# A change to a kernel

A Trainium2 kernel in raw Bass. Each change is traced through the code before it is run; then its result is given, and at the end why.

## The inputs

From the reference program:

~~~python
D_MODEL = 1024
BATCH = 1
SEQ = 256
DEPTH = 1
DELTA_HEAD_DIM = 128
DELTA_WIDTH = D_MODEL // 2
N_DELTA_HEADS = DELTA_WIDTH // DELTA_HEAD_DIM
SHORT_CONV = 5
CHUNK = 64
POOL_WINDOWS = (2, 4, 8, 16)
N_POOL_GROUPS = len(POOL_WINDOWS)
POOL_WIDTH = D_MODEL - DELTA_WIDTH
POOL_GROUP_DIM = POOL_WIDTH // N_POOL_GROUPS
MIX_WIDTH = DELTA_WIDTH + POOL_WIDTH
IN_COLS = 4 * DELTA_WIDTH + 4 * N_DELTA_HEADS + POOL_WIDTH
N_EXPERTS = 16
EC_CAPACITY = 2
EXPERT_FF = 2 * D_MODEL
RMS_EPS = 1e-6
D_MIX = D_MODEL
A_HEADS = 8
A_HEAD_DIM = 64
A_WIDTH = A_HEADS * A_HEAD_DIM
IDX_HEADS = 8
IDX_DIM = 32
TOPK_MAX = 256
B_HEADS = 4
B_KEY_DIM = 64
B_VAL_DIM = 128
B_WIDTH = B_HEADS * B_VAL_DIM
B_KEY_WIDTH = B_HEADS * B_KEY_DIM
GATE_RANK = 16
GATE_NORMALIZER = 16.0
N_BUCKETS = 32
MAX_DISTANCE = 128
D_FF = ((8 * D_MODEL + 3 * 256 - 1) // (3 * 256)) * 256
EPS = 1e-6
NEG = -1e30
D_IN = sum(SPLIT_SIZES)
_drawn_inputs = setup_inputs
def setup_inputs(seed=0):
    out = dict(first_inputs(seed))
    for name, value in second_inputs(seed + 1).items():
        if name != "x":
            out[name + "_2"] = value
    return out
def setup_inputs(seed=0):
    import zlib
    import numpy as np
    out = dict(_drawn_inputs(seed))
    spreads = {}
    factors = {'head_norm_w': 3.006,
     'b_gate_2': 8.0,
     'gla_norm_2': 6.703,
     'norm_ffn_2': 3.933,
     'norm_final_2': 8.042,
     'rel_bias_2': 5.717}
    for name, (base, spread) in spreads.items():
        noise = np.random.default_rng([zlib.crc32(name.encode()), seed]).standard_normal(out[name].shape)
        drawn = base * np.exp(spread * noise) if base else spread * noise
        out[name] = __import__('jax').numpy.asarray(drawn.astype(out[name].dtype))
    for name, factor in factors.items():
        out[name] = (out[name] * factor).astype(out[name].dtype)
    return out
~~~

## The kernel

This version passes the check below. Parts that the changes do not touch are left out, as marked.

~~~python
from contextlib import ExitStack
import math
import numpy as np
import concourse.bass as bass
from concourse import mybir
P = 128
T = 256
TT = T // P
D = 1024
DK = D // P
EPS = 1e-6
H = 4
# ... lines 13 to 21 left out
SLOT = 4096
# ... lines 23 to 26 left out
IDX_DIM = 32
# ... lines 28 to 73 left out
    half = n_buckets // 2
# ... lines 75 to 89 left out
VEC_ROWS = (("norm_mix_w", 8), ("norm_ffn_w", 8), ("norm_mix_2", 8), ("norm_final_w", 8), ("norm_ffn_2", 8), ("pool_scale", 4),
# ... lines 91 to 102 left out
XT = {'x': 0, 'h1': 4, 'x2': 8, 'x3': 12}
# ... lines 104 to 107 left out
PIECES = {'x': 0, 'mix1': 4, 'x2': 8, 'mix2': 12, 'x3': 16, 'h': 20}
# ... lines 109 to 111 left out
def build(nc, io, out):
# ... lines 113 to 120 left out
    with ctx:
        def sb(name, shape, dt=F32):
            return ctx.enter_context(nc.sbuf_tensor(name, shape, dt))
        def sb_r(name, shape):
            with nc.sbuf_tensor(name + "_r", shape, F32R) as rounded:
                pass
            return sb(name, shape), rounded
        with ExitStack() as slots:
            ring_r = [slots.enter_context(nc.sbuf_tensor(f"slot_r{s}", [P, SLOT], F32R)) for s in range(RING)]
        ring = sb("ring", [P, RING, SLOT])
        hres = sb("hres", [P, TT, D])
# ... lines 132 to 138 stand in the diff
        work0, work0_r = sb_r("work0", [P, 12 * W5])
        vrow = sb("vrow", [N_VEC, P])
        vecT = sb("vecT", [P, N_VEC])
        wab = sb("wab", [P, DK, 4 * H])
        cols = sb("cols", [P, 330])
        bank = [ctx.enter_context(nc.psum_tensor(f"bank{i}", [P, 512], F32)) for i in range(8)]
# ... lines 145 to 147 left out
        ident, ones = const("ident"), const("ones")
# ... lines 149 to 168 left out
        def sems(names):
            S.update((n, ctx.enter_context(nc.semaphore(n))) for n in names.split())
        S = Signals()
        sems("dve_chain act_chain pool_chain")
        sems("sumsq_ready root_ready rms_ready normed_ready xT_out chan_ready")
        sems("x_in cst_in vec_in gpar_in wab_in pool_in")
# ... lines 175 to 198 left out
        def work(i):
            return work0[:, W5 * i:W5 * (i + 1)] if i < 12 else ring[:, 5, W5 * (i - 12):W5 * (i - 11)]
# ... lines 201 to 205 left out
        sems("vrow_T vec_ready")
        sems("kqv_proj ab_proj u_proj z_proj tap_ready ab_used u_evac z_ready rs_bc_out rs_bc_ready")
        sems("conv_done conv_act sq_ready sumsq_out norm_sqrt norm_ready beta_ready soft_act kq_out kq_ready")
        sems("pool_diff pool_out poolT_ready")
        sems("tokT_out tok_ready vtok_ready graw_ready gcol_out gexp_in gexp_ready gcols_ready state_ready")
        sems("gbc_out dec_sub dec_exp nt_ready qkT_ready pool_scaled sd_ready qs_out os_ready")
        sems("lt_ready p1_out p1_copied x_out x_ready u_out uw_out u_ready uw_ready")
        sems("w_out_done vnew_ready sp_out o_out o_used filled og_ready odT_out odT_ready mix_out h1_ready")
# ... lines 214 to 303 left out
        def mix1_pe(pe):
# ... lines 305 to 376 left out
            def out_part(t, half, first):
                b, tok = 2 + 2 * t + half, slice(t * P, (t + 1) * P)
                w_ = unit_parts(pe, N_FIRST + half + (0 if first else 2), 4)
# ... lines 380 to 401 left out
        def mix1_act(act):
            act.wait_ge(S.conv_act, 6)
            for t in range(TT):
                act.wait_ge(S.tokT_out, t + 1)
                act.activation(ktok[:, t], heads(bank[(5, 6)[t]][:, :]), ACT.Copy).then_inc(S.tok_ready, 1)
            for t in range(TT):
                act.wait_ge(S.kq_out, t + 1)
                act.activation(kqs[t], bank[KQB[t]][:, :], ACT.Copy).then_inc(S.kq_ready, 1)
# ... lines 410 to 428 left out
            for li in range(1, len(LEVELS)):
                for i in range(4):
                    act.wait_ge(S.p1_out, 4 * li + i + 1)
                    act.activation(p1m(i), bank[2 * i][:, 0:W2], ACT.Copy).then_inc(S.p1_copied, 1)
                if li == 1:
                    for i in range(2):
                        act.activation(mh1[:, 4 + 2 * i:6 + 2 * i], poolT[:, 2 * i:2 * i + 2], ACT.Copy).then_inc(S.a_hi, 1)
                if li in (2, 3):
                    split_high(act, N_FIRST + li)
            for r in range(2):
                for q in range(2):
                    act.wait_ge(S.uw_out, 2 * r + q + 1)
                    for c in range(2):
                        act.activation(heads(wide(q, WT))[:, :, c * CHUNK:(c + 1) * CHUNK], heads(bank[4 * q + c][:, 0:W2]),
                                       ACT.Copy).then_inc(S.uw_ready, 1)
                for q in range(2):
                    step, t = 2 * r + q, tile_of(r, q)
                    if step == 0:
                        act.wait_ge(S.o_out, 1)
                        act.activation(oacc[:, t], bank[6][:, :], ACT.Copy).then_inc(S.o_used, 1)
# ... lines 449 to 468 left out
            for i in range(2):
                act.wait_ge(S.odT_ready, i + 1)
                act.activation(mh1[:, 2 * i:2 * i + 2], qk[:, 0, 2 * i:2 * i + 2], ACT.Copy).then_inc(S.a_hi, 1)
            act.activation(idle_r, cst[:, 0:W5], ACT.Copy).then_inc(S.filled, 1)
# ... lines 473 to 513 left out
        def mix1_dve(dve, link):
# ... lines 515 to 581 left out
            def add_output(step):
# ... lines 583 to 596 left out
                dve.tensor_tensor(o, o, bank[OB[step]][:, :], ALU.add).then_inc(S.o_used, 1)
# ... lines 598 to 623 left out
            for i, t in enumerate((1, 0)):
# ... lines 625 to 628 left out
                dve.scalar_tensor_tensor(oss[:, t], oss[:, t], 1.0 / DH, epsq[:, t], ALU.mult, ALU.add).then_inc(S.sumsq_ready, 1)
# ... lines 630 to 643 left out
            for t in range(TT):
                for half in range(2):
                    dve.wait_ge(S.mix_out, 2 * t + half + 2)
                    part = hres[:, t, half * W5:(half + 1) * W5]
                    dve.tensor_tensor(part, part, bank[2 + 2 * t + half][:, :], ALU.add).then_inc(S.h1_ready, 1)
# ... lines 649 to 655 left out
        sems("route_out lmax_ready prob_exp prob_ready")
        sems("spread_ready sel_ready idx_cols_ready")
# ... lines 658 to 681 left out
        sems("silu_ready h_ready hTm_out hTm_ready y_ready selT_ready scat_out scat_added")
        sems("small_in gather_out xg_ready slot_used gcols_now")
# ... lines 684 to 733 left out
        def index_columns(pe):
            pe.wait_ge(S.spread_ready, 2)
            pe.matmul(bank[5][:, 0:E], cols4, ident[0:E, 0:E], start=True, stop=True).then_inc(S.route_out, 1)
# ... lines 737 to 748 left out
        def route_act(act):
            for t in range(TT):
                act.wait_ge(S.h1_ready, 2 * t + 2)
                act.activation(work0[:, 0:2 * W5], hres[:, t], ACT.Square, accum_out=ss[:, t:t + 1]).then_inc(S.sumsq_ready, 1)
                act.wait_ge(S.sumsq_ready, SUMSQ["h1"] + t + 1)
                act.activation(ss[:, t:t + 1], ss[:, t:t + 1], ACT.Sqrt, bias=eps, scale=1.0 / D).then_inc(S.root_ready, 1)
# ... lines 755 to 763 left out
            for t in range(TT):
                act.activation(tokm[:, t], hres[:, t], ACT.Copy, scale=rs[:, t:t + 1]).then_inc(S.normed_ready, 1)
        def route_dve(dve, link):
# ... lines 767 to 806 left out
            dve.tensor_scalar(cols4.rearrange("p (a c) -> p a c", a=4), sorted_.unsqueeze(1).to_broadcast([E, 4, CAP]), -1.0, None,
                              ALU.add).then_inc(S.spread_ready, 1)
# ... lines 809 to 844 left out
        def expert_pair(pe, i, last=False):
            pe.wait_ge(S.xg_ready, i + 1)
            for a in range(PAIR):
                for part, b in enumerate((GB, UB2)):
                    for s in range(4):
                        n = SPE * a + 4 * part + s
                        w_ = expert_piece(pe, i, n)
# ... lines 852 to 870 left out
                for s in range(4):
                    n = SPE * a + 8 + s
                    w_ = expert_piece(pe, i, n)
# ... lines 874 to 896 left out
        def expert_pair_act(act, i, last=False):
            for a in range(PAIR):
# ... lines 899 to 901 left out
                act.activation(hT, bank[TB][:, :], ACT.Copy).then_inc(S.hTm_ready, 1)
# ... lines 903 to 912 left out
        def expert_pair_dve(dve, i, last=False):
            for a in range(PAIR):
                dve.tensor_copy(idx_now, idx4[:, bass.ds(PAIR * i + a, 1)]).then_inc(S.gcols_now, 1)
                dve.tensor_copy(gate_now[a].unsqueeze(2), probs[:, :, bass.ds(PAIR * i + a, 1)]).then_inc(S.gcols_now, 1)
# ... lines 917 to 935 left out
        def load_slot(sp, i, n):
# ... lines 937 to 947 left out
            elif isinstance(i, int) and n == ROUTE_PIECE:
                sp.dma_start(tokm[:, :, :].rearrange("p t d -> p (t d)"), piece[:, 1]).then_inc(S.wab_in, 16)
                sp.dma_start(chan[:, :, :].rearrange("p k t -> p (k t)"), piece[:, 0]).then_inc(S.wab_in, 16)
            elif isinstance(i, int) and n == EARLY_PIECE:
                sp.dma_start(early[:, :].rearrange("p (k c) -> p k c", k=rows // P), piece).then_inc(S.small_in, 16)
# ... lines 953 to 972 left out
        def mix1_wout(sp, units):
            mix1_freed = ((S.kqv_proj, 6), (S.u_proj, 1), (S.u_proj, 2), (S.pool_out, 2))
            w_out3 = io["w_out"].rearrange("o (k p) d -> (o p) k d", p=P)
            for n in units:
                sp.wait_ge(*mix1_freed[n])
                load_unit(sp, N_FIRST + n, w_out3[:, (4, 4, 0, 0)[n]:(8, 8, 4, 4)[n], (n % 2) * W5:(n % 2 + 1) * W5], 4)
# ... lines 979 to 986 stand in the diff
        sems("att_out att_ready kdT_out kdtok_ready ob_out st_out st_ready ob_copied ob_ready")
        sems("mixT_out")
        REL = P + T
        COPIES = 16
        rel_rows = nc.dram_tensor("rel_rows", [A_HEADS, COPIES, REL], F32, kind="Internal").ap()
        nf_bc = qk[:, 0].rearrange("p h t -> p (h t)")
# ... lines 993 to 996 left out
        KGW = IDX_DIM + GATE_RANK + IDX_HEADS
# ... lines 998 to 1002 left out
        vb = poolT[:, :, :].rearrange("p a t -> p (a t)").rearrange("p (t c) -> p t c", t=TT)
        og = tokm[:, 0].rearrange("p (t c) -> p t c", t=TT)
# ... lines 1005 to 1007 left out
        repeat = work(7)[0:IDX_DIM, 0:P]
# ... lines 1009 to 1024 left out
        flatc = chan[:, :, :].rearrange("p a t -> p (a t)")
        eb = flatc[:, 0:512].rearrange("p (j t) -> p j t", j=2)
        kdT = flatc[:, 512:1024].rearrange("p (j t) -> p j t", j=2)
        kdtok = flatc[:, 1024:1536].rearrange("p (t c) -> p t c", t=TT)
        stateB = flatc[:, 1536:2048].rearrange("p (j c) -> p j c", j=2)
# ... lines 1030 to 1063 left out
        def split_high(act, n):
            s, count = place(n)
            act.wait_ge(slot_in[s], count)
            act.activation(ring_r[s][:, UNIT:2 * UNIT], ring[:, s, 0:UNIT], ACT.Copy).then_inc(S.w_hi, 1)
# ... lines 1068 to 1103 left out
        def three(pe, out_, a, b, first=True, last=True, apart=False):
            for i, (x_, y_) in enumerate(((a[0], b[0]), (a[0], b[1]), (a[1], b[0]))):
                ins = pe.matmul(out_, x_, y_, start=first and i == 0, stop=last and i == 2,
                                skip_group_check=apart)
            return ins
# ... lines 1109 to 1112 left out
        def rel_pe(pe):
            pe.wait_ge(S.rel_in, 32)
            pe.matmul(bank[1][0:A_HEADS, :], relb, bucket, start=True, stop=True).then_inc(S.relrow_out, 1)
        def rel_loads(act):
            act.dma_start(relb, io["rel_bias_2"]).then_inc(S.rel_in, 16)
            act.dma_start(bucket, cst_in[0:32, where["bucket"][0]:where["bucket"][0] + 2 * T]).then_inc(S.rel_in, 16)
        def rel_rows_out(act):
            act.wait_ge(S.relrow_out, 1)
            act.activation(relrow, bank[1][0:A_HEADS, 0:REL], ACT.Copy, scale=-1.0).then_inc(S.act_chain, 1)
            act.wait_ge(S.act_chain, 3)
            act.dma_start(rel_rows, relrow.unsqueeze(1).to_broadcast([A_HEADS, COPIES, REL])).then_inc(S.relrow_stored, 16)
        def second_small_loads(sp):
            sp.wait_ge(S.slot_used, EARLY_PIECE + 1)
            sp.dma_start(nf_bc, io["norm_final_w"].rearrange("(o d) -> o d", o=1).to_broadcast([P, D])).then_inc(S.small_in, 16)
            sp.dma_start(wgu[IDX_DIM:, :], io["w_gate_up_2"].rearrange("o r c -> (o r) c")).then_inc(S.small_in, 16)
# ... lines 1128 to 1133 left out
        N_FIRST = len(FIRST_COLS)
        SECOND_FIRST = N_FIRST + len(MIX1_SLOTS)
# ... lines 1136 to 1143 left out
        def second_sync(sp):
# ... lines 1145 to 1155 left out
            sp.wait_ge(S.relrow_stored, 16)
# ... lines 1157 to 1165 left out
        def second_pe(pe):
# ... lines 1167 to 1174 left out
            def rows(n, b):
                w_ = unit_parts(pe, SECOND_FIRST + n, DK)
# ... lines 1177 to 1183 left out
            def toks(n, b, t, half):
                w_, tok = unit_parts(pe, SECOND_FIRST + n, DK), slice(t * P, (t + 1) * P)
# ... lines 1186 to 1232 left out
            def attention_out(t, half, i):
                tok = slice(t * P, (t + 1) * P)
                w_ = out_unit(2 * half + i)
# ... lines 1236 to 1249 left out
            def pT_(p):
# ... lines 1251 to 1254 left out
                for i in range(2):
                    for s in range(NS[t] // P):
                        at = i * NS[t] + s * P
                        ins = pe.transpose(bank[4][:, at:at + P], logit[(2 * p + i) % 4][:, s * P:(s + 1) * P], ident)
# ... lines 1259 to 1272 left out
            def gla_out(m):
                q, t, k = m // 8, m // 4 % 2, m % 4
                ins = three(pe, bank[2 * t + q // 2][:, (q % 2) * UC:(q % 2 + 1) * UC],
# ... lines 1276 to 1279 left out
            for k in range(DK):
                ins = three(pe, bank[0][0:KGW, 0:T], (kgw_hi[:, k, :], kgw_lo[:, k, :]), (xh2[:, k, :], xl2[:, k, :]),
                            k == 0, k == DK - 1)
            ins.then_inc(S.proj2_out, 1)
            pe.wait_ge(S.rms_ready, RMS["h2"] + 1)
            for t in range(TT):
                ins = pe.matmul(bank[1][:, t * P:(t + 1) * P], ss2[:, t:t + 1].to_broadcast([P, P]), ident, start=True, stop=True)
# ... lines 1287 to 1293 stand in the diff
                                ident[IDX_DIM:KGW, IDX_DIM + GATE_RANK:KGW], start=True, stop=True)
            ins.then_inc(S.proj2_out, 1)
            pe.wait_ge(S.small_in, 48)
            for j in range(2):
                ins = pe.matmul(bank[3][:, j * T:(j + 1) * T], wgu[IDX_DIM:, j * P:(j + 1) * P], kgw[IDX_DIM:IDX_DIM + GATE_RANK, :],
# ... lines 1299 to 1302 left out
            pe.wait_ge(S.rows2_evac, 3)
# ... lines 1304 to 1319 left out
            pe.wait_ge(S.rows2_evac, 5)
            rows(8, 0)
            gla_step(1)
            pe.wait_ge(S.rows2_evac, 7)
# ... lines 1324 to 1327 left out
            pe.wait_ge(S.rows2_evac, 8)
# ... lines 1329 to 1367 left out
        X3B = (4, 5, 2, 3)
        def x3_transposes(pe, t, pieces):
            for i in pieces:
                if i % 2 == 0:
                    pe.wait_ge(S.h1_ready, 4 + 2 * (1 - t) + i // 2 + 1)
                for k in (2 * i, 2 * i + 1):
                    ins = pe.transpose(bank[X3B[i]][:, (k % 2) * T + t * P:(k % 2) * T + (t + 1) * P],
                                       hres[:, t, k * P:(k + 1) * P], ident)
# ... lines 1376 to 1386 left out
        def second_act(act):
            for i in range(4):
                split_high_part(act, SECOND_FIRST, i)
            upper_parts(act, "x2", "norm_mix_2", X2B, xh2)
            act.wait_ge(slot_in[7], landed(7, "second", 3))
            act.activation(kgw_hi, kgw_w, ACT.Copy).then_inc(S.act_chain, 1)
            split_high(act, SECOND_FIRST + 1)
            act.wait_ge(S.scat_added, 4 * E - 1)
# ... lines 1395 to 1401 stand in the diff
                    .then_inc(S.act_chain, 1)
            act.wait_ge(S.act_chain, 6)
            act.wait_ge(S.sumsq_ready, SUMSQ["h2"] + 2)
            for t in range(TT):
                act.activation(ss2[:, t:t + 1], ss2[:, t:t + 1], ACT.Sqrt, bias=floor2[:, t:t + 1], scale=1.0 / D)\
                    .then_inc(S.root_ready, 1)
            act.activation(ss, ss, ACT.Sqrt, bias=eps, scale=1.0 / D).then_inc(S.root_ready, 1)
            def evac(n, out_, in_, scale=1.0, func=ACT.Copy, signal=True):
                act.wait_ge(S.proj2_out, n)
                ins = act.activation(out_, in_, func, scale=scale)
# ... lines 1412 to 1418 left out
            for t in range(TT):
                act.wait_ge(S.xT_out, XT["x2"] + 4)
                act.activation(hres[:, t], tokm[:, t], ACT.Copy, scale=rs[:, t:t + 1]).then_inc(S.normed_ready, 1)
# ... lines 1422 to 1425 left out
            def relus(t, first):
                act.wait_ge(S.dots_out, first // 4 + 1)
                for i in range(4):
                    if first:
                        act.wait_ge(S.relu_used, i + 1)
                    act.activation(relu[i].rearrange("p (j s) -> p j s", j=2)[:, :, 0:NS[t]], two(4 + i)[:, :, 0:NS[t]],
                                   ACT.Relu, scale=float(IDX_DIM) ** -0.5).then_inc(S.relu_ready, 1)
# ... lines 1433 to 1447 left out
            act.activation(kdtok, bank[6][:, :].rearrange("p (t c) -> p t c", t=TT), ACT.Copy).then_inc(S.kdtok_ready, 1)
# ... lines 1449 to 1451 left out
            def ob_copy(t):
                act.wait_ge(S.ob_out, 2 * t + 2)
                act.activation(ob[:, t], bank[4 + t][:, :], ACT.Copy).then_inc(S.ob_copied, 1)
# ... lines 1455 to 1472 left out
            for i in range(2):
                act.wait_ge(S.mixT_out, i + 1)
                for k in (2 * i, 2 * i + 1):
                    ins = act.activation(mix_hi[:, k], two(3 - 2 * i)[:, k % 2], ACT.Copy, scale=vec("gla_norm_2", k))
# ... lines 1477 to 1482 left out
            def attention_upper(t):
                act.wait_ge(S.pv_out, 4 * (2 - t))
                act.activation(xh2[:, 0:4, t * P:(t + 1) * P], bank[PV_BANK][:, :].rearrange("p (j t) -> p j t", j=4), ACT.Copy)\
                    .then_inc(S.a_hi, 1)
            act.wait_ge(S.relu_used, 8)
            for p in range(len(units) // 2):
# ... lines 1489 to 1494 left out
                act.activation(pT[p % 2][:, 0:2 * NS[t]], bank[4][:, 0:2 * NS[t]], ACT.Copy).then_inc(S.pT_ready, 1)
# ... lines 1496 to 1502 left out
            attention_upper(0)
            split_high(act, FF_FIRST + 2)
        def second_pool(pool, link):
            for i in range(4):
# ... lines 1507 to 1517 stand in the diff
            pool.memset(stateB, 0.0).then_inc(S.st_ready, 1)
            split_low(pool, SECOND_FIRST + 6, False)
            pool.wait_ge(S.gexp2_ready, 3)
            pool.wait_ge(S.rows2_evac, 4)
# ... lines 1522 to 1526 left out
            def biases(us):
                for u in us:
# ... lines 1529 to 1536 left out
                    pool.tensor_tensor(bmask[u % 4][:, 0:NS[t]], bias[t][:, h], addm[t], ALU.add).then_inc(S.biasmask_ready, 1)
# ... lines 1538 to 1547 left out
        def upper_parts(act, name, weight, banks, high):
            for k in range(DK):
                if k % 2 == 0:
                    act.wait_ge(S.xT_out, XT[name] + k // 2 + 1)
                ins = act.activation(high[:, k], bank[banks[k // 2]][:, (k % 2) * T:(k % 2 + 1) * T], ACT.Copy, scale=vec(weight, k))
                if k % 2:
                    ins.then_inc(S.a_hi, 1)
        def lower_parts(dve, piece, weight, banks, high, low, ks=range(DK)):
            for k in ks:
                if k % 2 == 0:
                    dve.wait_ge(S.a_hi, PIECES[piece] + k // 2 + 1)
                ins = dve.scalar_tensor_tensor(low[:, k], bank[banks[k // 2]][:, (k % 2) * T:(k % 2 + 1) * T], vec(weight, k),
                                               high[:, k].bitcast(F32), ALU.mult, ALU.subtract)
                if k % 2:
                    ins.then_inc(S.a_lo, 1)
        def second_dve(dve, link):
# ... lines 1564 to 1566 left out
            dve.tensor_tensor(tokm[:, 1], hres[:, 1], nf_bc, ALU.mult).then_inc(S.sumsq_ready, 1)
# ... lines 1568 to 1572 left out
            dve.tensor_scalar(floor2, ss, EPS / D, EPS * EPS, ALU.mult, ALU.add).then_inc(S.sumsq_ready, 1)
# ... lines 1574 to 1580 left out
            def scaled(n, out_, b, scale=1.0):
                dve.wait_ge(S.proj2_out, n)
                dve.scalar_tensor_tensor(out_, bank[b][:, :].rearrange("p (j t) -> p j t", j=2), scale,
                                         rs2_bc.unsqueeze(1).to_broadcast([P, 2, T]), ALU.mult, ALU.mult).then_inc(S.rows2_evac, 1)
            scaled(1, qiT, 5)
            dve.wait_ge(S.proj2_out, 2)
            dve.tensor_tensor(kgw, bank[0][0:KGW, 0:T], rs2_bc[0:KGW], ALU.mult).then_inc(S.rows2_evac, 1)
# ... lines 1588 to 1595 left out
            def weigh(t, first):
                ns = NS[t]
                acc = bank[2][:, t * P:t * P + ns]
                for i in range(4):
                    dve.wait_ge(S.relu_ready, first + i + 1)
                    for j in range(2):
                        r = relu[i][:, j * T:j * T + ns]
                        w_ = wi[:, t, 4 * j + i:4 * j + i + 1]
# ... lines 1604 to 1631 left out
            dve.wait_ge(S.rows2_evac, 4)
# ... lines 1633 to 1658 left out
            for t in range(TT):
# ... lines 1660 to 1662 left out
                dve.tensor_reduce(obss[:, t], squares.rearrange("p (h d) -> p h d", d=P), AX.X, ALU.add).then_inc(S.sumsq_ready, 1)
            def shifted(p):
# ... lines 1665 to 1667 left out
                for u in (2 * p, 2 * p + 1):
                    t, h = units[u]
                    dve.wait_ge(S.biasmask_ready, u + 1)
                    dve.tensor_tensor_reduce(logit[u % 4][:, 0:NS[t]], qk_place(u), bmask[u % 4][:, 0:NS[t]], 1.0,
                                             -3 * NEG, ALU.add, ALU.min, nmax[:, u % 8:u % 8 + 1]).then_inc(S.logit2_ready, 1)
# ... lines 1673 to 1714 left out
            attention_lower(0)
            split_low(dve, FF_FIRST + 1, True)
            for t in (1, 0):
                for half in range(2):
                    dve.wait_ge(S.mix_out, 5 + 2 * (1 - t) + half + 1)
# ... lines 1720 to 1734 stand in the diff
        ss4 = col(4)
        def out_squares(i):
            return work(8 + i)
        def ftile(i, n=1, rounded=False):
            return (work0_r if rounded else work0)[:, W5 * i:W5 * (i + n)]
        def h_full(g):
            return ftile(2 + g % 2).rearrange("p (f t) -> p f t", f=FB)
        def h_high(g):
            return ftile(g % 2, 1, True).rearrange("p (f t) -> p f t", f=FB)
# ... lines 1744 to 1750 stand in the diff
        ff_units.append(("d", NG - 1))
        UNIT_OF = {u: m for m, u in enumerate(ff_units)}
        def split_after(g):
            return [m for m in range(3 * g + 4, 3 * g + 7) if m < len(ff_units)]
        def unit_used(eng, m):
            kind, g = ff_units[m]
            if kind == "d":
                eng.wait_ge(S.ff_down_out, g + 1)
            else:
                eng.wait_ge(S.ff_g_out if kind == "g" else S.ff_u_out, FB * (g + 1))
        def ff_load(sp, m):
# ... lines 1762 to 1765 left out
            else:
                w_ = io["w_ffn_gate_2" if kind == "g" else "w_ffn_up_2"]
                src = w_.rearrange("o (k p) c -> (o p) k c", p=P)[:, :, FB * P * g:FB * P * (g + 1)]
            load_unit(sp, FF_FIRST + m, src, FB if kind == "d" else DK)
        def ff_sync(sp):
            freed = ((S.proj2_out, 19), (S.proj2_out, 21), (S.ob_out, 4)) + 5 * ((S.mix_out, 9),)
            for m in range(len(ff_units)):
# ... lines 1773 to 1779 left out
                if m == 7:
                    sp.dma_start(nf2_bc, io["norm_final_2"].rearrange("(o d) -> o d", o=1).to_broadcast([P, D]))\
                        .then_inc(S.small_in, 16)
            for t in range(TT):
                sp.wait_ge(S.out_ready, t + 1)
                sp.dma_start(out_tiles[:, t, 0:W5], hres[:, t, 0:W5]).then_inc(S.out_done, 16)
            sp.wait_ge(S.out_done, 64)
        def ff_pe(pe):
            def unit(kind, g):
                return unit_parts(pe, FF_FIRST + UNIT_OF[(kind, g)], FB if kind == "d" else DK)
            def down(g):
                wh, wl = unit("d", g)
                pe.wait_ge(S.a_lo, PIECES["h"] + FB * (g + 1))
                hh, hl = h_high(g), h_low(g)
                def part(f, t, half, order):
                    for i in order:
                        x_, y_ = ((hh, wh), (hh, wl), (hl, wh))[i]
                        ins = pe.matmul(bank[2 * t + half][:, :], x_[:, f, t * P:(t + 1) * P], y_[:, f, half * W5:(half + 1) * W5],
                                        start=(g + f + i == 0), stop=(g == NG - 1 and f == FB - 1 and i == 2))
                    return ins
                if g >= NG - 2:
                    return part
                for f in range(FB):
# ... lines 1803 to 1817 stand in the diff
                half_of(6, up, range(4))
                half_of(4, gate, range(4, DK)).then_inc(S.ff_g_out, 1)
                half_of(6, up, range(4, DK)).then_inc(S.ff_u_out, 1)
            for g in range(NG):
                gate, up = unit("g", g), unit("u", g)
                if g == 0:
# ... lines 1824 to 1842 stand in the diff
                    down(g - 1)
            late = down(NG - 2)
            def late_bank(part, t, half):
                for f in range(FB):
                    ins = part(f, t, half, range(3))
# ... lines 1848 to 1851 left out
            late_bank(final, 0, 0).then_inc(S.ff_out, 1)
            late_bank(final, 0, 1).then_inc(S.ff_out, 1)
            for half in range(2):
                late_bank(late, 1, half)
                late_bank(final, 1, half).then_inc(S.ff_out, 1)
        def ff_act(act):
            def squares3(t):
                act.wait_ge(S.h1_ready, 4 + 2 * (1 - t) + 2)
# ... lines 1860 to 1876 stand in the diff
                act.activation(h_high(g)[:, f], h_full(g)[:, f], ACT.Copy).then_inc(S.a_hi, 1)
                for m in split_after(g)[:1] if f == 0 else split_after(g)[1:]:
                    split_high(act, FF_FIRST + m)
            act.activation(warm, eps, ACT.Sqrt)
            for t in range(TT):
                for half in range(2):
                    act.wait_ge(S.h1_ready, 8 + 2 * t + half + 1)
                    act.activation(out_squares(2 * t + half), hres[:, t, half * W5:(half + 1) * W5], ACT.Square,
# ... lines 1885 to 1887 left out
                act.activation(ss[:, t:t + 1], ss4[:, 2 * t + 1:2 * t + 2], ACT.Sqrt, bias=floor2[:, t:t + 1], scale=1.0 / D)\
                    .then_inc(S.root_ready, 1)
                act.wait_ge(S.rms_ready, RMS["h3"] + 1 + 2 * t + 2)
                act.activation(hres[:, t, W5:], tokm[:, t, W5:], ACT.Copy, scale=rs[:, t:t + 1]).then_inc(S.normed_ready, 1)
                act.wait_ge(S.normed_ready, NORMED["out"] + t + 1)
                act.dma_start(out_tiles[:, t, W5:], hres[:, t, W5:]).then_inc(S.out_done, 16)
        def ff_pool(pool):
# ... lines 1895 to 1901 stand in the diff
            dve.wait_ge(S.rs_bc_out, 3)
            link(dve.tensor_copy(rs3_bc, bank[0][:, 0:T]))
            def scaled_gate(u):
# ... lines 1905 to 1919 stand in the diff
                for m in split_after(g)[:1] if f == 0 else split_after(g)[1:]:
                    split_low(dve, FF_FIRST + m, True)
            dve.wait_ge(S.small_in, 64)
            for t in range(TT):
                for half in range(2):
                    dve.wait_ge(S.ff_out, 2 * t + half + 1)
                    at = slice(half * W5, (half + 1) * W5)
                    part = hres[:, t, at]
                    dve.scalar_tensor_tensor(part, bank[2 * t + half][:, :], rs[:, t:t + 1], part, ALU.mult, ALU.add)\
                        .then_inc(S.h1_ready, 1)
                    dve.wait_ge(S.h1_ready, 8 + 2 * t + half + 1)
                    dve.tensor_tensor(tokm[:, t, at], part, nf2_bc[:, at], ALU.mult)
                    if half == 0:
                        dve.wait_ge(S.sumsq_ready, SUMSQ["out"] + 2 * t + 1)
                        dve.tensor_scalar(floor2[:, t:t + 1], ss4[:, 2 * t:2 * t + 1], 1.0 / D, EPS, ALU.mult, ALU.add)\
# ... lines 1935 to 1938 left out
                dve.tensor_scalar(hres[:, t, 0:W5], tokm[:, t, 0:W5], rs[:, t:t + 1], None, ALU.mult).then_inc(S.out_ready, 1)
# ... lines 1940 to 1943 left out
        def act_rest(act):
            mix1_act(act)
            route_act(act)
            act.wait_ge(S.relrow_stored, 16)
# ... lines 1948 to 1966 left out
        sems("out_done")
# ... lines 1968 to 1970 left out
        def _(sp):
            for t in range(TT):
                sp.dma_start(hres[:, t], x_in[:, t]).then_inc(S.x_in, 16)
            sp.dma_start(cst[:, 0:EARLY_W], cst_in[:, 0:EARLY_W]).then_inc(S.cst_in, 16)
            for n, c0 in enumerate(FIRST_COLS):
# ... lines 1976 to 1980 left out
                if n == 1:
                    sp.dma_start(pairw.rearrange("p (s k) -> p s k", k=2), io["norm_ffn_w"].rearrange("o (s p k) -> (o p) s k", p=P, k=2)).then_inc(S.gpar_in, 16)
                    for r in range(2):
                        for c, a in enumerate((slice(0, CHUNK), slice(CHUNK, P))):
                            for i, name in enumerate((("a_log_fwd", "dt_bias_fwd"), ("a_log_bwd", "dt_bias_bwd"))[c ^ r]):
                                at = (2 * r + i) * H
                                sp.dma_start(gpar[a, at:at + H], io[name].to_broadcast([CHUNK, H])).then_inc(S.gpar_in, 16)
# ... lines 1988 to 1993 left out
        def _(act):
# ... lines 1995 to 2006 left out
            act.activation(tokm[:, 1], hres[:, 1], ACT.Square, accum_out=ss[:, 1:2]).then_inc(S.sumsq_ready, 1)
            act.wait_ge(S.sumsq_ready, 2)
            act.activation(ss, ss, ACT.Sqrt, bias=eps, scale=1.0 / D).then_inc(S.root_ready, 1)
            act.wait_ge(S.rs_bc_out, 1)
            act.activation(rs_bc, bank[5][:, 0:T], ACT.Copy).then_inc(S.rs_bc_ready, 1)
            for i in range(4):
                split_high_part(act, 0, i)
                act.wait_ge(S.chan_ready, i + 1)
                act.activation(xh1[:, 2 * i:2 * i + 2], chan[:, 2 * i:2 * i + 2], ACT.Copy).then_inc(S.a_hi, 1)
# ... lines 2016 to 2050 left out
            for i, b in enumerate(UB[:1]):
                act.wait_ge(S.u_proj, i + 1)
                act.activation(cu[:, 2 * i:2 * i + 2, 8:8 + T],
                               bank[b][:, :].rearrange("p (j t) -> p j t", j=2), ACT.Copy).then_inc(S.u_evac, 1)
            silu(5)
            act.wait_ge(S.u_proj, 2)
            act.activation(cu[:, 2:4, 8:8 + T],
                           bank[UB[1]][:, :].rearrange("p (j t) -> p j t", j=2), ACT.Copy).then_inc(S.u_evac, 1)
# ... lines 2059 to 2073 left out
            def link(ins):
                n[0] += 1
                ins.then_inc(S.pool_chain, 1)
                pool.wait_ge(S.pool_chain, n[0])
# ... lines 2078 to 2094 left out
            def link(ins):
                n[0] += 1
                ins.then_inc(S.dve_chain, 1)
                dve.wait_ge(S.dve_chain, n[0])
# ... lines 2099 to 2163 left out
        def _(pe):
            pe.wait_ge(S.cst_in, 16)
            pe.wait_ge(S.x_in, 48)
            pe.transpose(bank[4][:, 0:N_MIX], vrow[0:N_MIX, :], ident[0:N_MIX, 0:N_MIX]).then_inc(S.vrow_T, 1)
# ... lines 2168 to 2179 left out
            pe.transpose(bank[7][:, 0:N_VEC], vrow[:, :], ident[0:N_VEC, 0:N_VEC]).then_inc(S.vrow_T, 1)
            def rows(n, banks, signal):
                for i, b in enumerate(banks):
                    w_ = unit_parts(pe, n + i, DK)
# ... lines 2184 to 2243 left out
def kernel(**inputs):
# ... lines 2245 to 2250 left out
    for name in _INS:
        a = _np.ascontiguousarray(inputs[name])
        arrays[f"in_{name}"] = a
        io[name] = nc.dram_tensor(f"in_{name}", a.shape, _mybir.dt.from_np(a.dtype), kind="ExternalInput").ap()
    table, _ = shape_constants()
    arrays["in_shape_consts"] = table
    io["shape_consts"] = nc.dram_tensor("in_shape_consts", table.shape, _mybir.dt.float32, kind="ExternalInput").ap()
# ... lines 2258 to 2261 left out
~~~

## The check

Each version is built for the chip and then run in the instruction-level simulator with its race detector on. The run must end, and the outputs must be finite and agree with the reference within bounds. A version can fail by a data race, a semaphore race, a deadlock, NaN or inf, wrong values, a read of memory that it has not written, or a refusal by the build. The simulator fills memory that was never written with NaN and refuses most reads of bytes that still belong to an earlier tile.

## Change 1, to the kernel above

~~~diff
--- before.py
+++ after.py
@@ -132,7 +132,7 @@
         chan, chan_r = sb_r("chan", [P, DK, T])
         tokm, tokm_r = sb_r("tokm", [P, TT, D])
         cst = sb("cst", [P, max(KEEP_W, MASKS_AT + SLOT // 2)])
-        early = sb("early", [P, SLOT])
+        early, early_r = sb_r("early", [P, SLOT])
         qk = early[:, 0:4 * W5].rearrange("p (a h t) -> p a h t", a=2, h=H)
         zs = early[:, 4 * W5:6 * W5].rearrange("p (t w) -> p t w", t=TT)
         poolT = early[:, 6 * W5:8 * W5].rearrange("p (h t) -> p h t", h=H)
@@ -979,8 +979,8 @@
             if 0 in units:
                 return
             sp.dma_start(rw, io["router_w"].rearrange("o (k p) e -> (o p) k e", p=P)).then_inc(S.wab_in, 16)
-        sems("hn_ready rel_in relrow_out relrow_stored")
-        sems("repeat_ready rows2_evac")
+        sems("pool_made rel_in relrow_out relrow_stored")
+        sems("rows2_evac")
         sems("proj2_out proj2_evac dots_out relu_ready relu_used mask_ready biasmask_ready")
         sems("loga_out sp_sub sp_ln cum_ready gexp2_ready qin_ready ff_scaled")
         sems("qk2_out logit2_ready p_ready pT_out pT_ready pv_out p_scaled")
@@ -1287,7 +1287,7 @@
             ins.then_inc(S.rs_bc_out, 1)
             rows(1, 6)
             pe.wait_ge(S.rows2_evac, 2)
-            pe.wait_ge(S.repeat_ready, 1)
+            pe.wait_ge(S.pool_made, 2)
             pe.matmul(bank[1][:, 0:T], repeat, kgw[0:IDX_DIM, :], start=True, stop=True)
             for t in range(TT):
                 ins = pe.matmul(bank[7][:, 8 * t:8 * t + IDX_HEADS], kgw[IDX_DIM:KGW, t * P:(t + 1) * P],
@@ -1395,7 +1395,7 @@
             act.activation(squares2, hres[:, 0], ACT.Square, accum_out=ss[:, 0:1]).then_inc(S.root_ready, 1)
             for t in range(TT):
                 if t == 0:
-                    act.wait_ge(S.hn_ready, 1)
+                    act.wait_ge(S.pool_made, 1)
                 else:
                     act.wait_ge(S.sumsq_ready, SUMSQ["h2"] + 1)
                 act.activation(work0[:, (3 + 2 * t) * W5:(5 + 2 * t) * W5], tokm[:, t], ACT.Square, accum_out=ss2[:, t:t + 1])\
@@ -1507,11 +1507,11 @@
                 split_low_part(pool, SECOND_FIRST, i)
             pool.wait_ge(S.small_in, 48)
             pool.wait_ge(S.scat_added, 4 * E - 1)
-            pool.tensor_tensor(tokm[:, 0], hres[:, 0], nf_bc, ALU.mult).then_inc(S.hn_ready, 1)
+            pool.tensor_tensor(tokm[:, 0], hres[:, 0], nf_bc, ALU.mult).then_inc(S.pool_made, 1)
             pool.wait_ge(S.slot_used, E * SPE)
             pool.wait_ge(S.scat_out, 4 * E)
             pool.tensor_copy(repeat.rearrange("p (r c) -> p r c", r=4),
-                             ident[0:IDX_DIM, 0:IDX_DIM].unsqueeze(1).to_broadcast([IDX_DIM, 4, IDX_DIM])).then_inc(S.repeat_ready, 1)
+                             ident[0:IDX_DIM, 0:IDX_DIM].unsqueeze(1).to_broadcast([IDX_DIM, 4, IDX_DIM])).then_inc(S.pool_made, 1)
             for n in range(1, 6):
                 split_low(pool, SECOND_FIRST + n, False)
             pool.wait_ge(S.proj2_out, 2)
@@ -1720,15 +1720,15 @@
                     part = hres[:, t, half * W5:(half + 1) * W5]
                     dve.tensor_tensor(part, part, bank[2 * t + half][:, :], ALU.add).then_inc(S.h1_ready, 1)
                     if t + half == 0:
-                        lower_parts(dve, "x3", "norm_ffn_2", X3B, xh, chan_r, range(DK // 2))
+                        lower_parts(dve, "x3", "norm_ffn_2", X3B, x3[:, :, 0], x3[:, :, 1], range(DK // 2))
                 if t:
                     split_low(dve, FF_FIRST + 2, True)
-        sems("ff_g_out ff_u_out ff_silu ff_h ff_down_out ff_out out_ready")
+        sems("ff_g_out ff_u_out ff_half ff_silu ff_h ff_down_out ff_out out_ready")
         sems("w_hi w_lo_dve w_lo_pool a_hi a_lo")
         FB = 2
         NFT = D_FF // P
         NG = NFT // FB
-        nf2_bc = poolT[:, :, :].rearrange("p a t -> p (a t)")
+        nf2_bc = flatc[:, 0:D]
         out_tiles = out.rearrange("b (tt p) d -> (b p) tt d", p=P)
         rs3_bc = work(9)[:, 0:T]
         ffg = (work(4)[:, 0:T], work(4)[:, T:2 * T])
@@ -1744,7 +1744,12 @@
         def h_low(g):
             return ftile(2 + g % 2, 1, True).rearrange("p (f t) -> p f t", f=FB)
         ffs = (work(10)[:, 0:T], work(10)[:, T:2 * T])
-        xh = ftile(5, 4, True).rearrange("p (k t) -> p k t", k=DK)
+        x3 = early_r[:, :].rearrange("p (k a t) -> p k a t", k=DK, a=2)
+        ffw = (work(5), work(6))
+        def gate_bank(u):
+            return 1 if u == 2 else 4 + u % 2
+        def up_bank(u):
+            return 2 if u == 2 else 6 + u % 2
         ff_units = [("g", 0), ("u", 0)]
         for gi in range(1, NG):
             ff_units += [("g", gi), ("u", gi), ("d", gi - 1)]
@@ -1803,15 +1808,19 @@
                     for t in range(TT):
                         for i in range(3):
                             for half in range(2):
+                                if g + f + t + i == 0 and half:
+                                    pe.wait_ge(S.ff_h, 3)
                                 ins = part(f, t, half, (i,))
                 ins.then_inc(S.ff_down_out, 1)
+            def both_parts(out_, wh, wl, k):
+                pe.matmul(out_[:, :], wh, x3[:, k].rearrange("p a t -> p (a t)"), start=k == 0, stop=False, skip_group_check=True)
+                return pe.matmul(out_[:, 0:T], wl, x3[:, k, 0], start=False, stop=k == DK - 1, skip_group_check=True)
             def first_tile(gate, up):
                 def half_of(b, w_, ks):
                     for k in ks:
                         if b == 4 and k % 2 == 0:
                             pe.wait_ge(S.a_lo, PIECES["x3"] + k // 2 + 1)
-                        ins = three(pe, bank[b][:, 0:T], (w_[0][:, k, 0:P], w_[1][:, k, 0:P]), (xh[:, k, :], chan_r[:, k, :]),
-                                    k == 0, k == DK - 1)
+                        ins = both_parts(bank[b], w_[0][:, k, 0:P], w_[1][:, k, 0:P], k)
                     return ins
                 half_of(4, gate, range(4))
                 x3_transposes(pe, 0, range(2, 4))
@@ -1824,19 +1833,18 @@
                     first_tile(gate, up)
                 for f in range(FB):
                     u = FB * g + f
-                    if u >= 2:
+                    if u > 2:
                         pe.wait_ge(S.ff_h, u - 1)
                     cols_ = slice(f * P, (f + 1) * P)
-                    for b, (wh, wl), done in ((4, gate, S.ff_g_out), (6, up, S.ff_u_out)):
-                        if u == 1 and b == 6:
+                    for b, (wh, wl), done in ((gate_bank(u), gate, S.ff_g_out), (up_bank(u), up, S.ff_u_out)):
+                        if u == 1 and b == up_bank(u):
                             pe.wait_ge(S.rms_ready, RMS["h3"] + 1)
                             for t in range(TT):
                                 ins = pe.matmul(bank[0][:, t * P:(t + 1) * P], rs[:, t:t + 1].to_broadcast([P, P]), ident,
                                                 start=True, stop=True)
                             ins.then_inc(S.rs_bc_out, 1)
                         for k in range(DK if u else 0):
-                            ins = three(pe, bank[b + u % 2][:, 0:T], (wh[:, k, cols_], wl[:, k, cols_]),
-                                        (xh[:, k, :], chan_r[:, k, :]), k == 0, k == DK - 1)
+                            ins = both_parts(bank[b], wh[:, k, cols_], wl[:, k, cols_], k)
                         if u:
                             ins.then_inc(done, 1)
                 if 0 < g < NG - 1:
@@ -1860,17 +1868,21 @@
                 act.wait_ge(S.sumsq_ready, SUMSQ["h3"] + 1 - t)
                 act.activation(squares2, hres[:, t], ACT.Square, accum_out=ss[:, t:t + 1]).then_inc(S.sumsq_ready, 1)
             squares3(1)
-            upper_parts(act, "x3", "norm_ffn_2", X3B, xh)
+            upper_parts(act, "x3", "norm_ffn_2", X3B, x3[:, :, 0])
             squares3(0)
             act.wait_ge(S.sumsq_ready, SUMSQ["h3"] + TT)
             act.activation(ss, ss, ACT.Sqrt, bias=eps, scale=1.0 / D).then_inc(S.root_ready, 1)
             split_high(act, FF_FIRST + 3)
             for u in range(NFT):
                 g, f = u // FB, u % FB
-                act.wait_ge(S.ff_scaled, u + 1)
+                act.wait_ge(S.ff_g_out, u + 1)
                 if u >= 2:
                     act.wait_ge(S.ff_h, u - 1)
+                act.activation(ffw[u % 2][:, 0:T], bank[gate_bank(u)][:, T:2 * T], ACT.Copy).then_inc(S.ff_half, 1)
+                act.wait_ge(S.ff_scaled, u + 1)
                 act.activation(ffs[u % 2], ffg[u % 2], ACT.Silu).then_inc(S.ff_silu, 1)
+                act.wait_ge(S.ff_u_out, u + 1)
+                act.activation(ffw[u % 2][:, T:2 * T], bank[up_bank(u)][:, T:2 * T], ACT.Copy).then_inc(S.ff_half, 1)
                 act.wait_ge(S.ff_h, u + 1)
                 if f == 0 and g >= 2:
                     act.wait_ge(S.ff_down_out, g - 1)
@@ -1895,7 +1907,7 @@
             for m in range(len(ff_units)):
                 split_low(pool, FF_FIRST + m, False)
         def ff_dve(dve, link):
-            lower_parts(dve, "x3", "norm_ffn_2", X3B, xh, chan_r, range(DK // 2, DK))
+            lower_parts(dve, "x3", "norm_ffn_2", X3B, x3[:, :, 0], x3[:, :, 1], range(DK // 2, DK))
             dve.wait_ge(S.root_ready, ROOT["h3"] + 1)
             dve.reciprocal(rs, ss).then_inc(S.rms_ready, 1)
             split_low(dve, FF_FIRST + 3, True)
@@ -1905,15 +1917,19 @@
                 dve.wait_ge(S.ff_g_out, u + 1)
                 if u >= 2:
                     dve.wait_ge(S.ff_silu, u - 1)
-                dve.tensor_tensor(ffg[u % 2], bank[4 + u % 2][:, 0:T], rs3_bc, ALU.mult).then_inc(S.ff_scaled, 1)
+                dve.wait_ge(S.ff_half, 2 * u + 1)
+                link(dve.tensor_tensor(ffg[u % 2], ffw[u % 2][:, 0:T], bank[gate_bank(u)][:, 0:T], ALU.add))
+                dve.tensor_tensor(ffg[u % 2], ffg[u % 2], rs3_bc, ALU.mult).then_inc(S.ff_scaled, 1)
             for u in range(NFT):
                 g, f = u // FB, u % FB
                 scaled_gate(u)
+                dve.wait_ge(S.ff_half, 2 * u + 2)
+                upper = ffw[u % 2][:, T:2 * T]
+                link(dve.tensor_tensor(upper, upper, bank[up_bank(u)][:, 0:T], ALU.add))
                 dve.wait_ge(S.ff_silu, u + 1)
-                dve.wait_ge(S.ff_u_out, u + 1)
                 if f == 0 and g >= 2:
                     dve.wait_ge(S.ff_down_out, g - 1)
-                dve.tensor_tensor(h_full(g)[:, f], ffs[u % 2], bank[6 + u % 2][:, 0:T], ALU.mult).then_inc(S.ff_h, 1)
+                dve.tensor_tensor(h_full(g)[:, f], ffs[u % 2], upper, ALU.mult).then_inc(S.ff_h, 1)
                 dve.wait_ge(S.a_hi, PIECES["h"] + u + 1)
                 dve.tensor_tensor(h_low(g)[:, f], h_full(g)[:, f], h_high(g)[:, f].bitcast(F32), ALU.subtract)\
                     .then_inc(S.a_lo, 1)
~~~

### Trace

1. Hunks in order.
 - `early` gains a float32r twin `early_r` of shape [P, 4096].
 - Semaphores `hn_ready` and `repeat_ready` become one, `pool_made`: PE waits 2, ACT waits 1, Pool increments twice.
 - x3 parts: `xh` (work 5 to 8) and `chan_r` are replaced by views of `early_r`.
 - New semaphore `ff_half`; `nf2_bc` moves from `poolT` to `flatc[:, 0:D]`.
 - New `ffw` in work(5), work(6); new bank functions, u = 2 using banks 1 and 2.
 - `down` gets a wait `ff_h, 3`; `both_parts` replaces `three` in the gate and up products.
 - ACT copies upper bank halves, DVE adds them to the lower halves.

2. `sb_r` opens and closes the rounded tensor, then allocates the plain one: one space, two names, as for `chan` and `tokm`. No SBUF growth. 8·2·256 = 4096, so `"p (k a t) -> p k a t"` fits exactly. Semaphores: two names removed, two added (`pool_made`, `ff_half`), so the total is unchanged.

3. `pool_made`. Can ACT's wait for 1 be met by the wrong increment? Pool issues `tensor_tensor(tokm[:, 0], ...)` first, then waits `slot_used` and `scat_out`, then the copy to `repeat`. The Trainium skill's PSUM page calls the GpSimdE queue strict FIFO, and its GPSIMD page has an instruction complete only when all eight cores are done. It also warns that consecutive Pool instructions are no barrier between cores, but neither instruction here reads the other's output. PE waits for 2, the sum of both, so it holds in any order. ACT's 1 rests on the queue order of a single incrementing engine. The suspicion closes there.

4. Who writes x3 before it is read? ACT `upper_parts(..., x3[:, :, 0])` writes the high part with `a_hi`; DVE `lower_parts(..., x3[:, :, 1], ...)` waits for `a_hi` and writes the low part with `a_lo`. k = 0..3 is done in `second_dve`, 4..7 in `ff_dve`. `half_of(4, ...)` waits `a_lo` at PIECES["x3"] + 1, +2, then +3, +4. Bank 6 follows on PE with the same ks. All reads are under `early_r`, the name written.

5. Is `early` free by then? Its printed second-stage views are `nf_bc` and `vb`. Piece 0 of x3 needs the t = 0 transposes, which wait `h1_ready` 7, hence `mix_out` 8. `vb` feeds the gated branch, whose normalised result goes into the output product; `nf_bc` is read at the start of the stage. The places of `squares2`, of the mix operands and of other `early` views are in lines left out, and `squares3(0)` writes `squares2` after `upper_parts`. No printed line puts any of them in `early`.

6. `nf2_bc` now covers `eb` and `kdT`. Its load comes at m = 7, whose entry in `freed` is `mix_out, 9` (entries 3 to 7 of the tuple). The old low parts of x3 in `chan_r` are gone, so no FFN reader of `chan` remains in the printed lines. The readers of `eb` and `kdT` lie before the output product. DVE reads `nf2_bc` after `small_in, 64`. Closed.

7. `both_parts`: at k = 0 a 512-column matmul with `start` clears the bank's bits and writes high·high left and high·low right. Then `wl` times high is added to columns 0:256, with `start=False`. At k = 1..7 both add. The left half is wh·xh + wl·xh, the right half wh·xl: together the same three products as before. The output is 512 fp32, one full bank, as the PSUM page permits. Does the right half never getting `stop` matter? The page says `last_mm` has no observable effect, and `skip_group_check=True` is given on both. Later, `down(0)` starts banks 1 and 2 without that flag; an objection there would need the unchecked matmuls to be tracked, which no printed line shows.

8. Banks by hand, taken before their first new writes.
 - u = 0: bank 4 held x3 piece 0, released by the `a_lo` wait for k = 0. Bank 6 comes after the attention work.
 - u = 1: bank 5 held piece 1, released by the second `a_lo` wait; bank 7.
 - u = 2: bank 1 held the t = 0, half = 1 output, read by DVE with `h1_ready` 8. PE waited for 8 in `x3_transposes(pe, 0, range(2, 4))`: 4 + 2 + 1 + 1 = 8. Bank 2 held piece 2, released by `a_lo` +3. So dropping the wait at u = 2 is sound.
 - u = 3: `ff_h` 2 frees banks 5 and 7. u = 4: `ff_h` 3 covers the tile u = 0 in banks 4 and 6.
 - Broadcast of `rs`: the test `b == up_bank(u)` at u = 1 is b == 7, once, after the gate, into bank 0, whose reader was `h1_ready` 7.

9. `down(0)` against u = 2. It waits `a_lo` for tiles 0 and 1. The first matmul goes to bank 0: `rs3_bc` was copied before any tile was scaled, so it is free. With half = 1 the next goes to bank 1, but first `pe.wait_ge(S.ff_h, 3)`. Bank 2 is written only at t = 1, later still. `ff_h` 3 follows DVE's adds from banks 1 and 2, and those follow `ff_half` 5 and 6 from ACT. Both readers are ordered; closed by the added wait.

10. ACT and DVE loop, u = 0. PE raises `ff_g_out` 1; ACT copies bank 4 right into `ffw[0]` left, `ff_half` 1. DVE, having waited 1, adds bank 4 left, linked, scales, `ff_scaled` 1. ACT runs Silu, waits `ff_u_out` 1, copies bank 6 right, `ff_half` 2. DVE adds in place, linked, waits `ff_silu` 1, multiplies, `ff_h` 1. ACT then forms the high part.
 u = 2: `ff_half` is 5 then 6. `ffw[0]` is rewritten after `ff_h` 1, which follows both DVE readers of tile 0; `ffs[0]` likewise. `ffg[0]` waits `ff_silu` 1.
 Last u = NFT − 1: 2·NFT increments in all, one writer, so the counts agree. ACT and DVE never read one bank at once, since each DVE add waits for ACT's copy.

11. Can the earlier `ff_g_out` or new `ff_u_out` wait close a cycle? PE at u = 2 needs units 2 and 3, split before the loop up to `FF_FIRST + 3`. u = 4 needs units 5 and 6, split after u = 1. `down(0)` needs unit 4, split after u = 0. Its `ff_h` 3 needs only PE work already issued (u = 2). DVE at u = 4 waits `ff_down_out` 1, which that releases. No cycle.

12. Operands: each `tensor_tensor` add takes one PSUM and one SBUF input, within the rule of at most one PSUM tensor. The in-place chains `ffg` and `upper` each have a `link`, needed because same-engine read-after-write is not safe otherwise. work(5) and work(6) were `xh`; `rs3_bc`, `ffg`, `ffs` and the `h` tiles are at 9, 4, 10 and 0 to 3, and `out_squares` at 8 to 11, so none of these overlaps work(5) or work(6).

13. No fault was found. The riskiest new access is bank 1 and bank 2 shared by tile u = 2 and the first `down`; it is closed by `pe.wait_ge(S.ff_h, 3)`. What stays open is unprinted placement in `early` and the unclosed right-half groups. The forecast is a pass.

Verdict before the run: it passes the check (chance of passing: 77 in 100).

### Result

The version passed the check. It also gave the right result on a Trainium2 chip.

## Why change 1 passed

A near version failed with a data race:

~~~text
PsumBankConflict: PSUM bank conflict (core 0): PE WRITE(bank1) and the earlier Activation READ(bank1) both use PSUM bank 1, partitions 0-31, and nothing orders them: the earlier instruction is Activation instruction #334 and engine PE is only synchronized with Activation instructions through #331.
Prior Instruction I-1028 : ACT Activation wait:S[ff_h]>=1 out=[dt.float32@work0_set+2560:[[6144, 128], [1, 256]]] in=[dt.float32@bank1_set+256:[[512, 128], [1, 256]], 0, 1, 0] func=ActivationFunctionType.Copy  update:S[ff_half]++1
[cut]
~~~

From that version to this one:

~~~diff
--- before.py
+++ after.py
@@ -1809,4 +1809,6 @@
                         for i in range(3):
                             for half in range(2):
+                                if g + f + t + i == 0 and half:
+                                    pe.wait_ge(S.ff_h, 3)
                                 ins = part(f, t, half, (i,))
                 ins.then_inc(S.ff_down_out, 1)
~~~

The riskiest place is PSUM bank 1. `gate_bank` and `up_bank` send tile u = 2 to banks 1 and 2, and `down(0)`, issued after tiles 2 and 3, accumulates into banks 0 to 3. Before its first matmul PE has waited, of the counts that the tiles raise, only for `ff_h` 2 and, inside `down`, for the `a_lo` counts of tiles 0 and 1. Nothing there shows that tile 2 has been read.

The near version lacks `pe.wait_ge(S.ff_h, 3)`. Its message names a PE write of bank 1 against an Activation read of `bank1_set+256` into `work0_set+2560`, waiting for `ff_h` 1. That is u = 2: u − 1 = 1, the right half of `gate_bank(2)`, going to work(5) since 5 · 512 = 2560.

With the wait, `ff_h` 3 follows DVE's two adds for tile 2, which follow `ff_half` 5 and 6, ACT's copies from banks 1 and 2. Bank 0 goes first and is free; bank 2 is written later on the same queue.

The rule is the message's bank check, and the PSUM page says the same: a TensorE write and a ScalarE read of one bank and quadrant collide. No run of the near version on a chip is shown. The earlier kernel kept gate and up products in banks 4 to 7, apart from the banks of `down`.

The trace in hindsight. The forecast was right. Step 9 decided it: it went to the shared bank 1, found `ff_h` 3 placed before the first half = 1 matmul, and traced it back through DVE's adds to `ff_half` 5 and 6. Step 8 prepared this with the bank table; its 4 + 2 + 1 + 1 = 8 recounts.



Step 5 rested on left-out views of `early`, and step 6 took the `mix_out, 9` entry for m = 7 while the lines that use `freed` are left out. The pass settles both for the simulator, and settles step 7's doubt: the simulator accepts right halves never given `stop` and a later `down` without `skip_group_check`.

To carry over. When a tile is moved into PSUM banks that a later accumulation also uses, check that the first matmul into each such bank waits for a count raised only after every reader of that tile, on ACT and on DVE.
